# A change to a kernel

A Trainium2 kernel in raw Bass. Each change is traced through the code before it is run; then its result is given, and at the end why.

## The inputs

From the reference program:

~~~python
D_MODEL = 1024
BATCH = 1
SEQ = 2048
DEPTH = 1
DEC_BATCH = 1
DEC_SEQ = 512
PAST_LEN = 128
GRID_W = 64
ATT_HEADS = 8
ATT_HEAD_DIM = 64
D_ATT = ATT_HEADS * ATT_HEAD_DIM
WIN_ROWS = 8
WIN_COLS = 16
SSM_HEADS = 8
SSM_HEAD_DIM = 64
D_SSM = SSM_HEADS * SSM_HEAD_DIM
SSM_GROUPS = 2
D_STATE = 128
D_CONV = 5
CHUNK = 128
D_MIX = D_ATT + D_SSM
CONV_CH = D_SSM + 2 * SSM_GROUPS * D_STATE
D_IN_PROJ = 3 * D_ATT + D_SSM + CONV_CH + 2 * SSM_HEADS
D_FF = ((8 * D_MODEL + 3 * 256 - 1) // (3 * 256)) * 256
EPS = 1e-6
kernel_name = 'hymba_natten_ssd_encoder'
_drawn_inputs = setup_inputs
def setup_inputs(seed: int = 0) -> dict:
    key = jax.random.key(seed)
    ks = jax.random.split(key, 24)
    f32 = jnp.float32
    L = DEPTH
    def nrm(k, shape, scale):
        return jax.random.normal(k, shape, f32) * scale
    def gain(k, shape):
        return 1.0 + 0.05 * jax.random.normal(k, shape, f32)
    def dt_bias(k):
        u = jax.random.uniform(k, (L, SSM_HEADS), f32)
        dt = jnp.exp(u * (math.log(0.1) - math.log(0.001)) + math.log(0.001))
        return dt + jnp.log(-jnp.expm1(-dt))
    return {
        'x_prompt': jax.random.normal(ks[0], (BATCH, SEQ, D_MODEL), f32),
        'x_sample': jax.random.normal(ks[1], (DEC_BATCH, DEC_SEQ, D_MODEL), f32),
        'norm1_w': gain(ks[2], (L, D_MODEL)),
        'w_in': nrm(ks[3], (L, D_MODEL, D_IN_PROJ), D_MODEL ** -0.5),
        'q_norm_w': gain(ks[4], (L, ATT_HEAD_DIM)),
        'k_norm_w': gain(ks[5], (L, ATT_HEAD_DIM)),
        'rpb': nrm(ks[6], (L, ATT_HEADS, 2 * WIN_ROWS - 1, 2 * WIN_COLS - 1), 0.1),
        'conv_w': nrm(ks[7], (L, D_CONV, CONV_CH), D_CONV ** -0.5),
        'conv_b': nrm(ks[8], (L, CONV_CH), 0.01),
        'dt_bias_f': dt_bias(ks[9]),
        'dt_bias_b': dt_bias(ks[10]),
        'A_log_f': jnp.log(jax.random.uniform(ks[11], (L, SSM_HEADS), f32, 1.0, 16.0)),
        'A_log_b': jnp.log(jax.random.uniform(ks[12], (L, SSM_HEADS), f32, 1.0, 16.0)),
        'D_skip': gain(ks[13], (L, SSM_HEADS)),
        'ssm_norm_w': gain(ks[14], (L, D_SSM)),
        'w_out': nrm(ks[15], (L, D_MIX, D_MODEL), D_MIX ** -0.5),
        'norm2_w': gain(ks[16], (L, D_MODEL)),
        'w_gate': nrm(ks[17], (L, D_MODEL, D_FF), D_MODEL ** -0.5),
        'w_up': nrm(ks[18], (L, D_MODEL, D_FF), D_MODEL ** -0.5),
        'w_down': nrm(ks[19], (L, D_FF, D_MODEL), D_FF ** -0.5),
    }
def setup_inputs(seed=0):
    import zlib
    import numpy as np
    out = dict(_drawn_inputs(seed))
    spreads = {}
    factors = {'q_norm_w': 8.0, 'k_norm_w': 8.0, 'rpb': 6.425, 'conv_b': 6.035, 'D_skip': 6.128}
    for name, (base, spread) in spreads.items():
        noise = np.random.default_rng([zlib.crc32(name.encode()), seed]).standard_normal(out[name].shape)
        drawn = base * np.exp(spread * noise) if base else spread * noise
        out[name] = __import__('jax').numpy.asarray(drawn.astype(out[name].dtype))
    for name, factor in factors.items():
        out[name] = (out[name] * factor).astype(out[name].dtype)
    return out
~~~

## The kernel

This version passes the check below. Parts that the changes do not touch are left out, as marked.

~~~python
from contextlib import ExitStack, contextmanager
import concourse.bass as bass
from concourse import mybir
ALU = mybir.AluOpType
ACT = mybir.ActivationFunctionType
AX_X = mybir.AxisListType.X
F32 = mybir.dt.float32
F32R = mybir.dt.float32r
BF16 = mybir.dt.bfloat16
P = 128
D_MODEL = 1024
D_FF = 2816
TB = 512
SEQ, DEC_SEQ = 2048, 512
T = SEQ + DEC_SEQ
NTB = T // TB
KD = D_MODEL // P
KF = D_FF // P
TT = TB // P
HEADS = 8
HEAD = 64
D_ATT = HEADS * HEAD
D_SSM = HEADS * HEAD
# ... lines 24 to 49 left out
def split_products(pe, out, w_hi, w_lo, x_hi, x_lo, first, last, resumed=False):
    pe.matmul(out, w_hi, x_hi, start=first, stop=False, skip_group_check=resumed)
    pe.matmul(out, w_hi, x_lo, start=False, stop=False, skip_group_check=resumed)
    return pe.matmul(out, w_lo, x_hi, start=False, stop=last, skip_group_check=resumed)
def in_proj_phase(nc, x, w_in, cols, qk_w, bias_pad, copies, ident_dram, w_ffn, w_down, q_s, k_s, v_s, z_s, dtT, xbcT, xcT,
                  w_ops, wd_ops):
    SLOTS = 12
# ... lines 57 to 61 left out
    KH = KD // 2
    KX = CONV_CH // P
    HALO = D_CONV // 2
    CB = 4
    LAST_CONVS = (3, 3, 2, 2, 3, 1, 2, 0)
    OPS = 7
    with ExitStack() as ctx:
        def sb(name, shape, dt=F32):
            return ctx.enter_context(nc.sbuf_tensor("i_" + name, shape, dt))
        sem = ctx.enter_context(phase_semaphores(nc, "i_"))
        def some(name, n):
            return [sem(f"{name}{i}") for i in range(n)]
        ident = sb("ident", [P, P])
        par_cols = sb("cols", [P, KD, 8])
        qk_rows = sb("qk_rows", [P, 2, HEAD])
        q_gain = sb("q_gain", [P, HEAD])
        eps = sb("eps", [P, 1])
        raw = sb("raw", [P, 2, 2 * KD * P])
        w_hi = sb("w_hi", [P, 2, 2 * KD * P], F32R)
        w_lo = sb("w_lo", [P, 2, 2 * KD * P], F32R)
        dt_raw = sb("dt_raw", [P, KD, P])
        dt_hi = sb("dt_hi", [P, KD, P], F32R)
        dt_lo = sb("dt_lo", [P, KD, P], F32R)
        x_t = sb("x_t", [P, TT, D_MODEL])
        junk = sb("junk", [P, D_MODEL])
        x_ss = sb("x_ss", [P, TT])
        x_ln = sb("x_ln", [P, TT])
        x_rstd = sb("x_rstd", [P, TT])
        h_f = sb("h_f", [P, KD, TB])
        h_hi = sb("h_hi", [P, KD, TB], F32R)
        h_lo = sb("h_lo", [P, KD, TB], F32R)
        ev = sb("ev", [P, TT, TB])
        dt_ev = sb("dt_ev", [P, TB])
        sq = sb("sq", [P, TT, TB])
        ss = sb("ss", [P, TT, HEADS])
        ss_ln = sb("ss_ln", [P, TT, HEADS])
        rstd = sb("rstd", [P, TT, HEADS])
        cx = sb("cx", [P, CB, TB + 2 * HALO])
        cy = sb("cy", [P, CB, TB])
        co = sb("co", [P, CB, TB])
        acc = ctx.enter_context(nc.psum_tensor("i_acc", [P, TT, TB], F32))
        ps_turn = ctx.enter_context(nc.psum_tensor("i_ps_turn", [P, KD, P], F32))
# ... lines 104 to 109 left out
        const_loaded = sem("const_loaded")
# ... lines 111 to 150 left out
        def wait_slot_used(eng, tb, s):
            if s % 2 == 0 and s not in (2, 4):
                eng.wait_ge(half_done, tb * 4 + (s - 4) // 2 if s >= 6 else tb * 4)
            elif s in (2, 4):
# ... lines 155 to 162 left out
        def turn_bank(tb, u):
            if isinstance(tb, int) and tb == 0 and u % 2:
                return acc[:, 0:2].rearrange("p b (k c) -> p (b k) c", c=P)
            return ps_turn[:]
        def convs(tb, s, conv):
            if isinstance(tb, int) and tb == NTB - 1:
# ... lines 169 to 172 left out
        def xbc_col(tb):
            return tb * TB + HALO + (2 * HALO if isinstance(tb, int) and tb == NTB - 1 else 0)
        block = ctx.enter_context(nc.Block())
        @block.sync
        def _(sp):
            w_src = w_in.rearrange("(k p) c -> p k c", p=P)
            x_src = x.rearrange("(t p) d -> p t d", p=P)
            def load_x(tb, u):
                if u == 0:
                    sp.wait_ge(h_turned, TT * tb)
                sp.dma_start(x_t[:, u:u + 1], x_src[:, bass.ds(tb * TT + u, 1), :]).then_inc(x_loaded[u], 16)
            def load_slot(tb, s):
# ... lines 185 to 187 left out
                if s < 4:
                    dst = raw[:, par].rearrange("p (k c) -> p k c", k=KD)
                    src = w_src[:, :, XBC0 + 2 * P * s:XBC0 + 2 * P * (s + 1)]
                else:
                    c0, k0 = COL[s - s % 2], KH * (s % 2)
                    dst = raw[:, par].rearrange("p (k c) -> p k c", k=KH)
                    src = w_src[:, k0:k0 + KH, c0:c0 + TB]
                sp.dma_start(dst, src).then_inc(slot_loaded[par], 16)
            def load_conv(tb, j):
                b, n = j % CB, tb * (KX // CB) + j // CB
                sp.wait_ge(taps_done[b], n)
                if j == 0:
                    sp.sem_inc(xbc_seen, 1)
                    if not isinstance(tb, int) or tb < NTB - 1:
# ... lines 202 to 205 left out
                sp.dma_start(cx[:, b], xbcT[j * P:(j + 1) * P, bass.ds(xbc_col(tb) - HALO, TB + 2 * HALO)]) \
                  .then_inc(cx_loaded[b], 16)
            load_x(0, 0)
            sp.dma_start(ident[:], ident_dram).then_inc(const_loaded, 16)
            sp.dma_start(par_cols[:], cols).then_inc(const_loaded, 16)
# ... lines 211 to 216 left out
            def store_rows(tb, s, dst):
                for u in range(TT):
                    sp.wait_ge(ev_ready[u], tb * USES + USE[s - 1] + 1)
                    sp.dma_start(dst[bass.ds(tb * TB + u * P, P), :], ev[:, u]).then_inc(ev_stored[u], 16)
            def store_conv(tb, j):
                b, n = j % CB, tb * (KX // CB) + j // CB
                sp.wait_ge(co_ready[b], n + 1)
                sp.dma_start(xcT[j * P:(j + 1) * P, bass.ds(tb * TB, TB)], co[:, b]).then_inc(co_stored[b], 16)
            def store(tb, s, conv):
# ... lines 226 to 231 left out
                if s == 3:
                    sp.wait_ge(dt_loaded, 32)
                    sp.wait_ge(dt_ev_ready, tb + 1)
                    sp.dma_start(dtT[:, bass.ds(tb * TB, TB)], dt_ev[P - 2 * HEADS:P]).then_inc(dt_stored, 16)
# ... lines 236 to 261 left out
        def _(act):
            def split_slot(tb, s):
# ... lines 264 to 269 left out
                act.copy(w_hi[:, par], raw[:, par]).then_inc(slot_hi_done[par], 1)
# ... lines 271 to 291 left out
            def h_high(tb, u):
                tok = slice(u * P, (u + 1) * P)
                act.wait_ge(h_f_done, TT * tb + u + 1)
                act.copy(h_hi[:, :, tok], h_f[:, :, tok]).then_inc(h_hi_done, 1)
# ... lines 296 to 312 left out
            def head_rstd(tb, s, u):
                m = tb * 2 + (s - 9) // 2
                act.wait_ge(ss_done[u], m + 1)
                act.activation(ss_ln[:, u], ss[:, u], ACT.Ln, scale=1.0 / HEAD, bias=eps[:]).then_inc(ln_done[u], 1)
# ... lines 317 to 373 left out
            act.copy(dt_hi[:], dt_raw[:]).then_inc(dt_hi_done, 1)
            blocks(act, token_block)
        @block.vector
        def _(dve):
# ... lines 378 to 388 left out
            def gain_h(tb, u):
                dve.wait_ge(h_turned, TT * tb + u + 1)
                dve.wait_ge(h_lo_done, TT * tb)
                dve.tensor_tensor(h_f[:, :, u * P:(u + 1) * P], turn_bank(tb, u),
                                  par_cols[:, :, 0:1].broadcast_to([P, KD, P]), ALU.mult).then_inc(h_f_done, 1)
# ... lines 394 to 458 left out
            dve.wait_ge(const_loaded, 32)
# ... lines 460 to 472 left out
            dve.tensor_tensor(dt_lo[:], dt_raw[:], dt_hi[:].bitcast(F32), ALU.subtract).then_inc(dt_lo_done, 1)
# ... lines 474 to 552 left out
        def _(pe):
            def turn(tb, u):
                pe.wait_ge(xn_done, TT * tb + u + 1)
                if not isinstance(tb, int) or tb > 0:
                    pe.wait_ge(h_f_done, TT * tb + u)
                elif u > 1:
                    pe.wait_ge(h_f_done, u - 1)
                for k in range(KD):
                    last = pe.transpose(turn_bank(tb, u)[:, k], x_t[:, u, k * P:(k + 1) * P], ident[:])
                last.then_inc(h_turned, 1)
            def token_block(tb, more, conv):
                pe.wait_ge(h_lo_done, TT * (tb + 1))
                for s in range(SLOTS):
                    par = s % 2
                    pe.wait_ge(slot_lo_done[par], tb * (SLOTS // 2) + s // 2 + 1)
                    if s < 4:
                        hi = w_hi[:, par].rearrange("p (k c) -> p k c", k=KD)
                        lo = w_lo[:, par].rearrange("p (k c) -> p k c", k=KD)
                        for half in range(2):
                            ft = 2 * s + half
                            u, c = ft % 4, slice(half * P, (half + 1) * P)
                            pe.wait_ge(ev_ready[u], tb * USES + ft // 4)
                            for k in range(KD):
                                last = split_products(pe, acc[:, u], hi[:, k, c], lo[:, k, c], h_hi[:, k], h_lo[:, k],
                                                      k == 0, k == KD - 1)
                            last.then_inc(acc_ready[u], 1)
                    if s == 3:
                        pe.wait_ge(dt_lo_done, 1)
                        pe.wait_ge(dt_ev_ready, tb)
                        for k in range(KD):
                            last = split_products(pe, ps_dt[:], dt_hi[:, k], dt_lo[:, k], h_hi[:, k], h_lo[:, k],
                                                  k == 0, k == KD - 1)
                        last.then_inc(dt_ready, 1)
                    if s >= 4:
                        kh = s % 2
                        hi = w_hi[:, par].rearrange("p (k c) -> p k c", k=KH)
                        lo = w_lo[:, par].rearrange("p (k c) -> p k c", k=KH)
                        for u in range(TT):
                            tok = slice(u * P, (u + 1) * P)
                            if kh == 0:
                                pe.wait_ge(ev_ready[u], tb * USES + USE[s])
                            for k in range(KH):
                                last = split_products(pe, acc[:, u], h_hi[:, kh * KH + k, tok], h_lo[:, kh * KH + k, tok],
# ... lines 596 to 604 left out
            pe.wait_ge(const_loaded, 32)
# ... lines 606 to 608 left out
class ScanOperands:
    def __init__(self, nc, ctx, sem):
        def sb(name, shape, dt=F32):
            return ctx.enter_context(nc.sbuf_tensor("c_" + name, shape, dt))
        self.area = sb("area", [P, T])
        self.dt_t = self.area[0:2 * HEADS]
        self.ident = sb("ident", [P, P])
# ... lines 616 to 620 left out
        self.const_loaded = sem("const_loaded")
        self.dt_loaded = sem("dt_loaded")
def attention_phase(nc, q_s, k_s, v_s, copies, masks, ident_dram, mixT, scan, scan_sources):
    NT = 20
    COLT = 4
    BANDS = NT // COLT
    NTOK = T // P
# ... lines 628 to 636 left out
    FIRST_GROUP_AT = {3 * g + 1: g for g in range(BANDS)}
    MASK0, MASKS = HEAD, 48
    BR, BC = 16, 48
    with ExitStack() as ctx:
        def sb(name, shape, dt=F32):
            return ctx.enter_context(nc.sbuf_tensor("a_" + name, shape, dt))
        sem = ctx.enter_context(phase_semaphores(nc, "a_"))
        def some(name, n):
            return [sem(f"{name}{i}") for i in range(n)]
        ident = sb("ident", [P, P])
        qa = [sb(f"qa{i}", [P, T], F32R) for i in range(2)]
        qb = [sb(f"qb{i}", [P, T], F32R) for i in range(2)]
        ka = [sb(f"ka{i}", [P, T], F32R) for i in range(2)]
        kb = [sb(f"kb{i}", [P, T], F32R) for i in range(2)]
        v = sb("v", [P, 2, COLT * KG, HEAD])
        q_raw = sb("q_raw", [P, 2, NTOK, 2, HEAD])
        k_raw = sb("k_raw", [P, 2, NTOK, 2, HEAD])
        bias = sb("bias", [P, 2, BR, BC])
        prob = sb("prob", [P, 4, TB])
        probT = sb("probT", [P, 2, TT, P])
        top = sb("top", [P, 4])
        neg_top = sb("neg_top", [P, 4])
        total = sb("total", [P, 2, COLT])
        inv = sb("inv", [P, 2, COLT])
        one = sb("one", [P, 1])
        o_tok = sb("o_tok", [P, NT, 2, HEAD])
        outT = sb("outT", [P, T])
        ps_s = [ctx.enter_context(nc.psum_tensor(f"a_ps_s{i}", [P, TB], F32)) for i in range(2)]
        ps_p = [ctx.enter_context(nc.psum_tensor(f"a_ps_p{i}", [P, TT, P], F32)) for i in range(2)]
        ps_q = ctx.enter_context(nc.psum_tensor("a_ps_q", [P, TT, P], F32))
        ps_k = ctx.enter_context(nc.psum_tensor("a_ps_k", [P, TT, P], F32))
        ps_o = [ctx.enter_context(nc.psum_tensor(f"a_ps_o{i}", [P, COLT, P], F32)) for i in range(2)]
        const_loaded = sem("const_loaded")
        masks_set = some("masks_set", 2)
        qk_loaded = some("qk_loaded", 2)
        first_loaded = some("first_loaded", BANDS)
        v_loaded = some("v_loaded", 2)
        bias_loaded = some("bias_loaded", 2)
        qa_high = sem("qa_high")
        q_turned = sem("q_turned")
        k_turned = sem("k_turned")
        qa_out = sem("qa_out")
        qb_out = sem("qb_out")
        ka_out = sem("ka_out")
        kb_out = sem("kb_out")
        scored = sem("scored")
        score_seen = sem("score_seen")
# ... lines 684 to 694 left out
        o_stored = some("o_stored", BANDS)
        def wait(eng, s, n):
            if not isinstance(n, int) or n > 0:
# ... lines 698 to 703 left out
        def number(head):
            return 2 * head[0] + head[1]
# ... lines 706 to 717 left out
            if first and head[1] == 0:
                return None
            return ((head[0], 0) if head[1] == 1 else (head[0] - 1, 1)), a - lag + NT
        block = ctx.enter_context(nc.Block())
        @block.sync
        def _(sp):
            q_src = q_s.rearrange("(t p) d -> p t d", p=P)
            k_src = k_s.rearrange("(t p) d -> p t d", p=P)
            v_src = v_s.rearrange("(m r c) d -> r c m d", r=4, c=GRID_W)
            skewed = copies[BIAS_SKEW:BIAS_SKEW + 16 * (PITCH - 1)].rearrange("(j x) -> j x", j=16)
            def load_qk(head):
                d = bass.ds(number(head) * HEAD, HEAD)
                for twin in range(2):
                    sp.dma_start(q_raw[:, head[1], :, twin], q_src[:, :, d]).then_inc(qk_loaded[head[1]], 16)
                    sp.dma_start(k_raw[:, head[1], :, twin], k_src[:, :, d]).then_inc(qk_loaded[head[1]], 16)
            def load_bias(head):
                for i in range(8):
                    at = bass.ds(number(head) * (PR * PC) + (7 - i) * PC, BR * PC)
                    src = skewed[:, at].rearrange("j (r c) -> j r c", c=PC)[:, :, 0:BC]
                    sp.dma_start(bias[16 * i:16 * i + 16, head[1]], src).then_inc(bias_loaded[head[1]], 16)
            def load_v(head):
                d = bass.ds(number(head) * HEAD, HEAD)
                for c in range(COLT):
                    for r in range(4):
                        sp.dma_start(v[32 * r:32 * r + 32, head[1], c * KG:(c + 1) * KG],
                                     v_src[r, COL[c]:COL[c] + 32, :, d]).then_inc(v_loaded[head[1]], 16)
            for g in range(BANDS):
                t = slice(g * TT, (g + 1) * TT)
                for twin in range(2):
                    sp.dma_start(q_raw[:, 0, t, twin], q_src[:, t, 0:HEAD]).then_inc(first_loaded[g], 16)
                    sp.dma_start(k_raw[:, 0, t, twin], k_src[:, t, 0:HEAD]).then_inc(first_loaded[g], 16)
                if g == 0:
                    sp.dma_start(ident[:], ident_dram).then_inc(const_loaded, 16)
            load_qk((0, 1))
            load_bias((0, 0))
            load_v((0, 0))
            load_bias((0, 1))
            load_v((0, 1))
            with sp.Fori(0, HEADS // 2 - 1) as i:
                for par in range(2):
                    head = (i, par)
                    sp.wait_ge(q_turned, BANDS * (number(head) + 1))
                    sp.wait_ge(k_turned, BANDS * (number(head) + 1))
                    load_qk((i + 1, par))
                    sp.wait_ge(topped, NT * (number(head) + 1))
                    load_bias((i + 1, par))
                    sp.wait_ge(weighed, NT * (number(head) + 1))
                    load_v((i + 1, par))
            dt_src, const_srcs = scan_sources
            sp.dma_start(scan.dt_t, dt_src).then_inc(scan.dt_loaded, 16)
            for tile, src in zip((scan.ident, scan.ident_bf, scan.upper, scan.masks, scan.rows, scan.gain), const_srcs):
                sp.dma_start(tile[:], src).then_inc(scan.const_loaded, 16)
        @block.gpsimd
        def _(pool):
            def twin_q_high(head, g):
                n, cols = BANDS * number(head) + g, slice(g * TB, (g + 1) * TB)
                wait(pool, scored, NT * (number(head) - 1))
                pool.wait_ge(qa_high, n + 1)
                high = qa[head[1]][0:HEAD, cols].bitcast(F32)
                pool.tensor_tensor(qb[head[1]][0:HEAD, cols], high, one[0:HEAD].broadcast_to([HEAD, TB]), ALU.mult).then_inc(qb_out, 1)
            def pair(i, first, last):
                for par in range(2):
                    if not (last and par == 1):
                        for g in range(BANDS):
# ... lines 782 to 788 left out
            for g in range(BANDS):
                twin_q_high((0, 0), g)
            pairs(pool, pair)
            for b in range(BANDS):
                pool.wait_ge(o_stored[b], 16 * HEADS // 2)
        @block.vector
        def _(dve):
            def out_q_low(head, g):
                n, cols, low = BANDS * number(head) + g, slice(g * TB, (g + 1) * TB), slice(HEAD, 2 * HEAD)
                dve.wait_ge(q_turned, n + 1)
                dve.wait_ge(qa_high, n + 1)
                side = qa[head[1]][low, cols].rearrange("p (t i j) -> p t i j", t=COLT, i=8)
                dve.tensor_tensor(side, by_tile(ps_q[low]), side.bitcast(F32), ALU.subtract).then_inc(qa_out, 1)
            def out_k_low(head, g):
                n, cols = BANDS * number(head) + g, slice(g * TB, (g + 1) * TB)
                wait(dve, scored, NT * (number(head) - 1))
                dve.wait_ge(ka_out, n + 1)
                dve.tensor_tensor(kb[head[1]][0:HEAD, cols], ps_k[0:HEAD].rearrange("p t c -> p (t c)"),
                                  ka[head[1]][0:HEAD, cols].bitcast(F32), ALU.subtract).then_inc(kb_out, 1)
            def add_bias(head, a):
                G, b, c = NT * number(head) + a, a // COLT, a % COLT
# ... lines 810 to 821 left out
            def negate(head, a):
                G = NT * number(head) + a
# ... lines 824 to 826 left out
            def invert(head, b):
                B, s = BANDS * number(head) + b, band_slot(head, b)
                dve.wait_ge(exped, COLT * (B + 1))
                dve.reciprocal(inv[:, s], total[:, s]).then_inc(inverted, 1)
            def out_band(head, b):
                B, s = BANDS * number(head) + b, band_slot(head, b)
                dve.wait_ge(weighed, COLT * (B + 1))
                dve.wait_ge(inverted, B + 1)
                wait(dve, o_turned, BANDS * head[0] + b + 1 - BANDS)
                dve.tensor_tensor(o_tok[:, COLT * b:COLT * (b + 1), head[1]], ps_o[s][:, :, 0:HEAD],
                                  inv[:, s].unsqueeze(2).broadcast_to([P, COLT, HEAD]), ALU.mult).then_inc(o_out, 1)
            def put(i, b):
                dve.wait_ge(o_turned, BANDS * i + b + 1)
# ... lines 840 to 861 left out
            for g in range(BANDS):
# ... lines 863 to 866 left out
            put(end[0], BANDS - 2)
            invert(end, BANDS - 1)
            out_band(end, BANDS - 1)
            put(end[0], BANDS - 1)
        @block.scalar
        def _(act):
            def out_q_high(head, g):
                n, cols = BANDS * number(head) + g, slice(g * TB, (g + 1) * TB)
                wait(act, scored, NT * (number(head) - 1))
                act.wait_ge(q_turned, n + 1)
                act.copy(qa[head[1]][:, cols].rearrange("p (t i j) -> p t i j", t=COLT, i=8), by_tile(ps_q[:])) \
                   .then_inc(qa_high, 1)
            def out_k(head, g):
                n, cols = BANDS * number(head) + g, slice(g * TB, (g + 1) * TB)
                wait(act, scored, NT * (number(head) - 1))
                act.wait_ge(k_turned, n + 1)
                act.copy(ka[head[1]][:, cols], ps_k[:].rearrange("p t c -> p (t c)")).then_inc(ka_out, 1)
            def exp(head, a):
                G, n, s, c = NT * number(head) + a, COUNT[a // COLT] * P, band_slot(head, a // COLT), a % COLT
                act.wait_ge(biased, G + 1)
                if c == 0:
                    wait(act, inverted, BANDS * number(head) + a // COLT - 1)
                act.activation(prob[:, a % 4, 0:n], prob[:, a % 4, 0:n], ACT.Exp, bias=neg_top[:, a % 4:a % 4 + 1],
                               accum_out=total[:, s, c:c + 1]).then_inc(exped, 1)
            def out_p(head, a):
                G, n = NT * number(head) + a, COUNT[a // COLT]
# ... lines 893 to 895 left out
            def store(head, b):
                act.wait_ge(t_out, BANDS * head[0] + b + 1)
                act.dma_start(mixT[bass.ds(head[0] * P, P), b * TB:(b + 1) * TB], outT[:, b * TB:(b + 1) * TB]) \
# ... lines 899 to 916 left out
            for g in range(BANDS):
                out_q_high((0, 0), g)
                out_k((0, 0), g)
            pairs(act, pair)
            end = (HEADS // 2 - 1, 1)
            for a in range(NT - LAG_TURN, NT):
                out_p(end, a)
            store(end, BANDS - 2)
            store(end, BANDS - 1)
        @block.tensor
        def _(pe):
            def turn_q(head, g):
                n = BANDS * number(head) + g
                if isinstance(head[0], int) and head == (0, 0):
                    pe.wait_ge(first_loaded[g], 64)
                elif g == 0:
                    pe.wait_ge(qk_loaded[head[1]], 64 * (head[0] + head[1]))
                wait(pe, qa_out, n)
                for t in range(TT):
                    last = pe.transpose(ps_q[:, t], q_raw[:, head[1], g * TT + t].rearrange("p s d -> p (s d)"), ident[:])
                last.then_inc(q_turned, 1)
            def turn_k(head, g):
                n = BANDS * number(head) + g
                wait(pe, ka_out, n)
                wait(pe, kb_out, n)
                for t in range(TT):
                    last = pe.transpose(ps_k[:, t], k_raw[:, head[1], g * TT + t].rearrange("p s d -> p (s d)"), ident[:])
                last.then_inc(k_turned, 1)
            def scores(head, a):
                G, b, c, par = NT * number(head) + a, a // COLT, a % COLT, head[1]
                if a == 0:
                    pe.wait_ge(masks_set[par], 32)
                    for s in (qa_out, qb_out, ka_out, kb_out):
                        pe.wait_ge(s, BANDS * (number(head) + 1))
                wait(pe, topped, G - 1)
                rows = slice(4 * FIRST[b], 4 * (FIRST[b] + COUNT[b]))
                cols = slice(COL[c], COL[c] + 32)
# ... lines 954 to 961 left out
            def turn_p(head, a):
                G = NT * number(head) + a
                pe.wait_ge(exped, G + 1)
                wait(pe, p_out, G - 1)
                for j in range(COUNT[a // COLT]):
                    last = pe.transpose(ps_p[a % 2][:, j], prob[:, a % 4, j * P:(j + 1) * P], ident[:])
                last.then_inc(p_turned, 1)
            def weigh(head, a):
                G, b, c, par = NT * number(head) + a, a // COLT, a % COLT, head[1]
                if a == 0:
                    pe.wait_ge(v_loaded[par], 16 * 16 * (head[0] + 1))
                if c == 0:
                    wait(pe, o_out, BANDS * number(head) + b - 1)
                    if par == 1 and b > 1:
                        pe.wait_ge(t_out, BANDS * head[0] + b - 1)
                    elif par == 0 and b < 2:
                        wait(pe, t_out, BANDS * head[0] + b + 4 - BANDS)
                pe.wait_ge(p_out, G + 1)
                for j in range(COUNT[b]):
                    last = pe.matmul(ps_o[band_slot(head, b)][:, c, 0:HEAD], probT[:, a % 2, j],
                                     v[:, par, c * KG + FIRST[b] + j], start=j == 0, stop=j == COUNT[b] - 1)
                last.then_inc(weighed, 1)
            def turn_o(i, b):
                pe.wait_ge(o_out, BANDS * (2 * i + 1) + b + 1)
                for t in range(COLT):
                    last = pe.transpose(ps_o[band_slot((i, 1), b)][:, t], o_tok[:, COLT * b + t].rearrange("p s d -> p (s d)"), ident[:])
# ... lines 988 to 1008 left out
            pe.wait_ge(const_loaded, 16)
            for g in range(BANDS):
# ... lines 1011 to 1015 left out
            turn_o(end[0], BANDS - 2)
# ... lines 1017 to 1019 left out
            turn_o(end[0], BANDS - 1)
def ssd_phase(nc, xcT, z_s, pick, mixT, scan):
# ... lines 1022 to 1027 left out
    GW = GH * HEAD
    A_, NB, E_, DT, CD, W_ = (H2 * i for i in range(6))
    KX, KB = D_SSM // P, GROUPS
    with ExitStack() as ctx:
        def sb(name, shape, dt=F32):
            return ctx.enter_context(nc.sbuf_tensor("s_" + name, shape, dt))
# ... lines 1034 to 1036 left out
        dt_t, ident, ident_bf, upper, masks, rows, gain = (scan.dt_t, scan.ident, scan.ident_bf, scan.upper, scan.masks,
# ... lines 1038 to 1046 left out
        def heads(x):
            return x.rearrange("p (h d) -> p h d", d=HEAD)
        def by_head(x, n=HEAD):
            return x.unsqueeze(2).broadcast_to([P, x.shape[1], n])
        const_loaded, dt_loaded = scan.const_loaded, scan.dt_loaded
        picks_loaded = sem("picks_loaded")
        sums_moved = sem("sums_moved")
        with ExitStack() as ctx1:
            def sb1(name, shape, dt=F32):
                return ctx1.enter_context(nc.sbuf_tensor("s1_" + name, shape, dt))
            def ps1(name, shape):
                return ctx1.enter_context(nc.psum_tensor("s1_" + name, shape, F32))
# ... lines 1059 to 1116 left out
            with nc.Block() as block:
                @block.sync
                def _(sp):
                    src = xcT.rearrange("(k p) t -> p k t", p=P)
                    with sp.Fori(0, PAIRS) as i:
                        c = sp.snap(NCH - 1 - 2 * i)
                        for par in range(2):
                            sp.wait_ge(const_loaded, 16 * 6)
# ... lines 1125 to 1135 left out
                def _(dve):
# ... lines 1137 to 1150 left out
                    dve.wait_ge(const_loaded, 16 * 6)
# ... lines 1152 to 1212 left out
                def _(act):
                    u, na, s, z, p, v = (t[:] for t in tmp)
                    act.preload_act_table_set(LOG_EXP)
                    act.wait_ge(const_loaded, 16 * 6)
# ... lines 1217 to 1225 left out
                    def out_x(i, par, c):
# ... lines 1227 to 1230 left out
                        act.copy(sums_bf[0:H2, bass.ds(c * P, P)], ps_b[par][0:H2, KB]).then_inc(sum_high_done[par], 1)
                    def out_s(i, par, c):
                        act.wait_ge(sum_rest_done[par], i + 1)
                        act.copy(sum_mid[:, bass.ds(c * P, P)], sum_rest[:, par]).then_inc(sum_mid_done[par], 1)
# ... lines 1235 to 1238 left out
                def _(pool):
# ... lines 1240 to 1247 left out
                    def next_a(i, par, c):
                        if not isinstance(i, int) or i > 0:
                            pool.wait_ge(x_turned[par], i)
                        pool.tensor_copy(a_now[:, par].unsqueeze(2), a_f_b[:, :, at(c)]).then_inc(a_ready[par], 1)
                    next_a(0, 0, NCH - 1)
                    pool.wait_ge(tables_made, 1)
                    def pair(i, last):
                        c = NCH - 1 - 2 * i if last else pool.snap(NCH - 1 - 2 * i)
                        for par in range(2):
# ... lines 1257 to 1266 left out
                            pool.tensor_tensor(sum_low[:, bass.ds((c - par) * P, P)], sum_rest[:, par],
                                               sum_mid[:, bass.ds((c - par) * P, P)], ALU.subtract).then_inc(sum_low_done[par], 1)
# ... lines 1269 to 1272 left out
                def _(pe):
                    pe.wait_ge(const_loaded, 16 * 6)
# ... lines 1275 to 1309 left out
        with ExitStack() as ctx2:
            def sb2(name, shape, dt=F32):
                return ctx2.enter_context(nc.sbuf_tensor("s2_" + name, shape, dt))
            def ps2(name, shape):
                return ctx2.enter_context(nc.psum_tensor("s2_" + name, shape, F32))
# ... lines 1315 to 1379 left out
            with nc.Block() as block:
                @block.sync
                def _(sp):
# ... lines 1383 to 1393 left out
                    def store(i, par):
                        sp.wait_ge(t_out, chunk(i, par) + 1)
                        sp.dma_start(dst[:, K0:, bass.ds(chunk(i, par) * P, P)], gT[:, par]).then_inc(g_stored[par], 16)
# ... lines 1397 to 1412 left out
                def _(dve):
                    def mix(i, par):
# ... lines 1415 to 1420 left out
                        dve.tensor_tensor(decay[:, par, 0], decay[:, par, 0],
                                          cb[:, par, 0].unsqueeze(1).broadcast_to([P, GH, P]), ALU.mult).then_inc(m_done[0], 1)
# ... lines 1423 to 1463 left out
                def _(pool):
                    def mix(i, par):
# ... lines 1466 to 1471 left out
                        pool.tensor_tensor(decay[:, par, 2], decay[:, par, 2],
                                           cb[:, par, 1].unsqueeze(1).broadcast_to([P, GH, P]), ALU.mult).then_inc(m_done[1], 1)
                    def step(now, after, later, before):
# ... lines 1475 to 1480 left out
                        pool.wait_ge(const_loaded, 16 * 6)
# ... lines 1482 to 1492 left out
                def _(act):
                    def decays(i, par, quarters):
                        c = chunk(i, par)
                        act.wait_ge(y_ready[par], i)
                        for q in quarters:
                            if q == 0:
# ... lines 1499 to 1501 left out
                                act.copy(tab_c[:, par:par + 1], tab[:, bass.ds(c, 1), 0:NTAB]).then_inc(tab_done, 1)
# ... lines 1503 to 1605 left out
def out_proj_phase(nc, mixT, w_out, x, norm_w, ident_dram, x1, h_ops):
    PAIRS = T // P // 2
    BANKS = D_MODEL // TB
    KH = KD // 2
    with ExitStack() as ctx:
        def sb(name, shape, dt=F32):
            return ctx.enter_context(nc.sbuf_tensor("o_" + name, shape, dt))
# ... lines 1613 to 1615 left out
        ident = sb("ident", [P, P])
# ... lines 1617 to 1619 left out
        w_hi = sb("w_hi", [P, KD, D_MODEL], F32R)
        w_lo = sb("w_lo", [P, KD, D_MODEL], F32R)
# ... lines 1622 to 1635 left out
        const_loaded = sem("const_loaded")
# ... lines 1637 to 1667 left out
        def _(sp):
# ... lines 1669 to 1676 left out
            for k in range(KD):
                sp.dma_start(w_raw[:, k], w_src[:, k]).then_inc(w_loaded[k], 16)
                if k == 1:
                    sp.dma_start(ident[:], ident_dram).then_inc(const_loaded, 16)
                    sp.dma_start(gain[:], norm_w).then_inc(const_loaded, 16)
# ... lines 1682 to 1686 left out
        def _(act):
# ... lines 1688 to 1710 left out
            for k in range(KD):
                act.wait_ge(w_loaded[k], 16)
                act.copy(w_hi[:, k], w_raw[:, k]).then_inc(w_hi_done, 1)
            steps(act, step)
        @block.vector
        def _(dve):
# ... lines 1717 to 1720 left out
            def add_x(i, par):
# ... lines 1722 to 1724 left out
                for b in range(BANKS):
                    c = slice(b * TB, (b + 1) * TB)
# ... lines 1727 to 1732 left out
            def out_turned(i, par):
# ... lines 1734 to 1737 left out
                dve.tensor_tensor(h2[:, par], ps_turn[par][:], gain[:].unsqueeze(2).broadcast_to([P, KD, P]), ALU.mult) \
# ... lines 1739 to 1763 left out
            for k in range(KD):
                dve.wait_ge(w_hi_done, k + 1)
                dve.tensor_tensor(w_lo[:, k], w_raw[:, k], w_hi[:, k].bitcast(F32), ALU.subtract).then_inc(w_lo_done, 1)
            dve.wait_ge(const_loaded, 32)
# ... lines 1768 to 1771 left out
        def _(pool):
# ... lines 1773 to 1775 left out
            def store_h2(i, par):
                cols = slice(i * P, (i + 1) * P)
# ... lines 1778 to 1797 left out
        def _(pe):
            def products(i, par):
                pe.wait_ge(mix_lo_done[par], i + 1)
                pe.wait_ge(x1_made[par], BANKS * i)
                for k in range(KD):
                    if isinstance(i, int) and i == par == 0:
                        pe.wait_ge(w_lo_done, k + 1)
                    for b in range(BANKS):
                        c = slice(b * TB, (b + 1) * TB)
                        last = split_products(pe, acc[par][:, b], mix_hi[:, par, k], mix_lo[:, par, k],
                                              w_hi[:, k, c], w_lo[:, k, c], k == 0, k == KD - 1)
                last.then_inc(acc_ready[par], 1)
            def turn(i, par):
                pe.wait_ge(xn_done[par], i + 1)
                pe.wait_ge(h2_made[par], i)
                for k in range(KD):
                    last = pe.transpose(ps_turn[par][:, k], xn[:, par, k * P:(k + 1) * P], ident[:])
                last.then_inc(turned[par], 1)
            def step(now, after, before):
                products(*now)
                if before:
                    turn(*before)
            pe.wait_ge(const_loaded, 32)
            steps(pe, step)
            turn(PAIRS - 1, 1)
def ffn_up_phase(nc, h_ops, w_ffn, w_ops, hid_ops):
    KH = KD // 2
    SLOTS = 7
    RING = 2 * SLOTS
    LAG = 4
    BLOCK_N = (448, 448, 384)
    BLOCK_AT = (0, 448, 896)
    NB = 448
    BANK = (0, 1, 2, 3, 0, 2, 3)
    QUARTER = {0: 1, 4: 2, 5: 3}
    SUM = {1: 1, 2: 2, 3: 0, 6: 3}
    C11, C12, C21, C22 = range(4)
    with ExitStack() as ctx:
        def sb(name, shape, dt=F32):
            return ctx.enter_context(nc.sbuf_tensor("u_" + name, shape, dt))
        sem = ctx.enter_context(phase_semaphores(nc, "u_"))
        def some(name, n):
            return [sem(f"{name}{i}") for i in range(n)]
        h_hi = sb("h_hi", [P, SLOTS, KH, NB], F32R)
        h_lo = sb("h_lo", [P, SLOTS, KH, NB], F32R)
        w_hi = sb("w_hi", [P, RING, KH * P], F32R)
        w_lo = sb("w_lo", [P, RING, KH * P], F32R)
        w_raw = sb("w_raw", [P, 2 * len(QUARTER), KH * P])
        u2 = sb("u2", [P, 2, NB])
        u3 = sb("u3", [P, 2, NB])
        gate = sb("gate", [P, 4, NB])
        hid = sb("hid", [P, 4, NB])
# ... lines 1850 to 1852 left out
        first_loaded = some("first_loaded", KH)
# ... lines 1854 to 1872 left out
        def wait(eng, s, n):
            if not isinstance(n, int) or n > 0:
# ... lines 1875 to 1883 left out
        def weights(n):
# ... lines 1885 to 1887 left out
            return w_lo[:, n].bitcast(F32)
# ... lines 1889 to 1892 left out
        def _(sp):
# ... lines 1894 to 1900 left out
            def load_h(b, j):
                n = BLOCK_N[b]
                sp.dma_start(h_lo[:, j, :, 0:n].bitcast(F32), h_ops[j, :, :, BLOCK_AT[b]:BLOCK_AT[b] + n]) \
                  .then_inc(h_loaded[j], 16)
            def put(g, j, tile):
                b, i = g // FP, g % FP
                n = BLOCK_N[b]
                return sp.dma_start(hid_ops[j, i, :, BLOCK_AT[b]:BLOCK_AT[b] + n], tile[:, 0:n])
# ... lines 1909 to 1917 left out
            for k in range(KH):
                sp.dma_start(h_lo[:, 0, k].bitcast(F32), h_ops[0, :, k, 0:NB]).then_inc(first_loaded[k], 16)
# ... lines 1920 to 1942 left out
        def _(act):
            def split_w(g, n):
                act.wait_ge(w_loaded[n], 16 * (g + 1))
                act.copy(w_hi[:, n], weights(n)).then_inc(w_hi_done, 1)
            def split_h(b, j):
                n = BLOCK_N[b]
                act.wait_ge(h_loaded[j], 16 * (b + (j > 0)))
                act.copy(h_hi[:, j, :, 0:n], h_lo[:, j, :, 0:n].bitcast(F32)).then_inc(h_hi_done, 1)
            def split_first():
                for k in range(KH):
                    act.wait_ge(first_loaded[k], 16)
                    act.copy(h_hi[:, 0, k], h_lo[:, 0, k].bitcast(F32)).then_inc(first_hi_done, 1)
# ... lines 1955 to 2117 left out
def ffn_down_phase(nc, hid_ops, w_down, wd_ops, x1, y):
    SLOTS = 7
    RING = 10
# ... lines 2121 to 2128 left out
    with ExitStack() as ctx:
        def sb(name, shape, dt=F32):
            return ctx.enter_context(nc.sbuf_tensor("d_" + name, shape, dt))
        sem = ctx.enter_context(phase_semaphores(nc, "d_"))
        def some(name, n):
            return [sem(f"{name}{i}") for i in range(n)]
        raw = sb("raw", [P, RING, 2 * TB])
# ... lines 2136 to 2171 left out
        def _(sp):
            def load(n):
# ... lines 2174 to 2183 left out
                sp.dma_start(raw[:, r, 0:TB], src).then_inc(loaded[r], 16)
                sp.dma_start(raw[:, r, TB:TB + w], hid_ops[j, k, :, first * P:first * P + w]).then_inc(loaded[r], 16)
# ... lines 2186 to 2209 left out
        def _(act):
            def split(n):
# ... lines 2212 to 2216 left out
                act.copy(hi[:, r, 0:TB + w], raw[:, r, 0:TB + w]).then_inc(hi_done, 1)
# ... lines 2218 to 2344 left out
def kernel(**inputs):
# ... lines 2346 to 2360 left out
    arrays = dict(
# ... lines 2362 to 2366 left out
        ident=np.eye(P, dtype=np.float32), ident_bf=np.eye(P).astype(mybir.dt.np(BF16)),
# ... lines 2368 to 2378 left out
~~~

## The check

Each version is built for the chip and then run in the instruction-level simulator with its race detector on. The run must end, and the outputs must be finite and agree with the reference within bounds. A version can fail by a data race, a semaphore race, a deadlock, NaN or inf, wrong values, a read of memory that it has not written, or a refusal by the build. The simulator fills memory that was never written with NaN and refuses most reads of bytes that still belong to an earlier tile. The race detector takes semaphore waits and drains, with what follows from them, as order. Queue order serves between TensorE's matmuls and transposes, except in the row-tile case below; on another engine it does not order a compute instruction's write after an earlier compute instruction's read, whatever the distance. It also counts as data races, when nothing orders them, two engines on one PSUM bank and 32-partition quadrant, reads included; two matmuls from different row tiles of one tiling mode into one bank and quadrant; and two Pool instructions in which different Q7 cores both read or both write the same 16 partitions, the cores being counted from each operand's start partition. A wait on an engine's compute instruction covers its earlier compute instructions. Most reads of SBUF or PSUM bytes last written under another tensor's name are refused, padding included.

## Change 1, to the kernel above

~~~diff
--- before.py
+++ after.py
@@ -649,8 +649,8 @@
         ka = [sb(f"ka{i}", [P, T], F32R) for i in range(2)]
         kb = [sb(f"kb{i}", [P, T], F32R) for i in range(2)]
         v = sb("v", [P, 2, COLT * KG, HEAD])
-        q_raw = sb("q_raw", [P, 2, NTOK, 2, HEAD])
-        k_raw = sb("k_raw", [P, 2, NTOK, 2, HEAD])
+        q_raw = sb("q_raw", [P, NTOK, 2 * HEAD])
+        k_raw = sb("k_raw", [P, NTOK, 2 * HEAD])
         bias = sb("bias", [P, 2, BR, BC])
         prob = sb("prob", [P, 4, TB])
         probT = sb("probT", [P, 2, TT, P])
@@ -668,8 +668,7 @@
         ps_o = [ctx.enter_context(nc.psum_tensor(f"a_ps_o{i}", [P, COLT, P], F32)) for i in range(2)]
         const_loaded = sem("const_loaded")
         masks_set = some("masks_set", 2)
-        qk_loaded = some("qk_loaded", 2)
-        first_loaded = some("first_loaded", BANDS)
+        qk_loaded = some("qk_loaded", BANDS)
         v_loaded = some("v_loaded", 2)
         bias_loaded = some("bias_loaded", 2)
         qa_high = sem("qa_high")
@@ -725,11 +724,10 @@
             k_src = k_s.rearrange("(t p) d -> p t d", p=P)
             v_src = v_s.rearrange("(m r c) d -> r c m d", r=4, c=GRID_W)
             skewed = copies[BIAS_SKEW:BIAS_SKEW + 16 * (PITCH - 1)].rearrange("(j x) -> j x", j=16)
-            def load_qk(head):
-                d = bass.ds(number(head) * HEAD, HEAD)
-                for twin in range(2):
-                    sp.dma_start(q_raw[:, head[1], :, twin], q_src[:, :, d]).then_inc(qk_loaded[head[1]], 16)
-                    sp.dma_start(k_raw[:, head[1], :, twin], k_src[:, :, d]).then_inc(qk_loaded[head[1]], 16)
+            def load_qk(i, g):
+                t, d = slice(g * TT, (g + 1) * TT), bass.ds(i * 2 * HEAD, 2 * HEAD)
+                sp.dma_start(q_raw[:, t], q_src[:, t, d]).then_inc(qk_loaded[g], 16)
+                sp.dma_start(k_raw[:, t], k_src[:, t, d]).then_inc(qk_loaded[g], 16)
             def load_bias(head):
                 for i in range(8):
                     at = bass.ds(number(head) * (PR * PC) + (7 - i) * PC, BR * PC)
@@ -741,24 +739,20 @@
                     for r in range(4):
                         sp.dma_start(v[32 * r:32 * r + 32, head[1], c * KG:(c + 1) * KG],
                                      v_src[r, COL[c]:COL[c] + 32, :, d]).then_inc(v_loaded[head[1]], 16)
+            sp.dma_start(ident[:], ident_dram).then_inc(const_loaded, 16)
             for g in range(BANDS):
-                t = slice(g * TT, (g + 1) * TT)
-                for twin in range(2):
-                    sp.dma_start(q_raw[:, 0, t, twin], q_src[:, t, 0:HEAD]).then_inc(first_loaded[g], 16)
-                    sp.dma_start(k_raw[:, 0, t, twin], k_src[:, t, 0:HEAD]).then_inc(first_loaded[g], 16)
-                if g == 0:
-                    sp.dma_start(ident[:], ident_dram).then_inc(const_loaded, 16)
-            load_qk((0, 1))
+                load_qk(0, g)
             load_bias((0, 0))
             load_v((0, 0))
             load_bias((0, 1))
             load_v((0, 1))
             with sp.Fori(0, HEADS // 2 - 1) as i:
+                for g in range(BANDS):
+                    sp.wait_ge(q_turned, BANDS * number((i, 1)) + g + 1)
+                    sp.wait_ge(k_turned, BANDS * number((i, 1)) + g + 1)
+                    load_qk(i + 1, g)
                 for par in range(2):
                     head = (i, par)
-                    sp.wait_ge(q_turned, BANDS * (number(head) + 1))
-                    sp.wait_ge(k_turned, BANDS * (number(head) + 1))
-                    load_qk((i + 1, par))
                     sp.wait_ge(topped, NT * (number(head) + 1))
                     load_bias((i + 1, par))
                     sp.wait_ge(weighed, NT * (number(head) + 1))
@@ -925,22 +919,22 @@
             store(end, BANDS - 1)
         @block.tensor
         def _(pe):
+            def twice(raw, head, t):
+                return raw[:, t, head[1] * HEAD:(head[1] + 1) * HEAD].unsqueeze(1).broadcast_to([P, 2, HEAD])
             def turn_q(head, g):
                 n = BANDS * number(head) + g
-                if isinstance(head[0], int) and head == (0, 0):
-                    pe.wait_ge(first_loaded[g], 64)
-                elif g == 0:
-                    pe.wait_ge(qk_loaded[head[1]], 64 * (head[0] + head[1]))
+                if head[1] == 0:
+                    pe.wait_ge(qk_loaded[g], 32 * (head[0] + 1))
                 wait(pe, qa_out, n)
                 for t in range(TT):
-                    last = pe.transpose(ps_q[:, t], q_raw[:, head[1], g * TT + t].rearrange("p s d -> p (s d)"), ident[:])
+                    last = pe.transpose(ps_q[:, t], twice(q_raw, head, g * TT + t), ident[:])
                 last.then_inc(q_turned, 1)
             def turn_k(head, g):
                 n = BANDS * number(head) + g
                 wait(pe, ka_out, n)
                 wait(pe, kb_out, n)
                 for t in range(TT):
-                    last = pe.transpose(ps_k[:, t], k_raw[:, head[1], g * TT + t].rearrange("p s d -> p (s d)"), ident[:])
+                    last = pe.transpose(ps_k[:, t], twice(k_raw, head, g * TT + t), ident[:])
                 last.then_inc(k_turned, 1)
             def scores(head, a):
                 G, b, c, par = NT * number(head) + a, a // COLT, a % COLT, head[1]
~~~

### Trace

1. The hunks in order.
 - Hunk 1: `q_raw` and `k_raw` go from `[P, 2, NTOK, 2, HEAD]` to `[P, NTOK, 2 * HEAD]`.
 - Hunk 2: `qk_loaded` becomes five semaphores, one per band; `first_loaded` is removed.
 - Hunk 3: `load_qk(head)` becomes `load_qk(i, g)`, which moves one band of both heads of a pair.
 - Hunk 4: the prologue loads `ident` first, then five bands. In the `Fori`, five pairs of waits on `q_turned` and `k_turned` precede the loads, ahead of the bias and `v` loads.
 - Hunk 5: PE gets `twice`, a broadcast view; `turn_q` waits on `qk_loaded[g]` only when `head[1] == 0`; both turns take `twice(...)` as input.

2. Shapes and space. The old tile took 2·20·2·64·4 = 20480 bytes per partition, the new one 20·128·4 = 10240. Two tiles shrink by 20480 bytes together, so space cannot run out. Five semaphores replace 2 + 5 = 7, also a reduction.

3. DMA operands. `q_src` is `[p, t, d]`. For g = 4, `t = slice(16, 20)` ends exactly at NTOK = 2560/128 = 20. Column range `i*128 .. i*128+128` for i = 3 is 384..512 = D_ATT, in bounds. Destination `q_raw[:, t]` is `[128, 4, 128]` and the source is `[128, 4, 128]`. Head (i, 0) has number 2i, hence source columns 128i..128i+63, landing in 0..63; head (i, 1) lands in 64..127. `twice` reads `head[1] * HEAD`, so each head gets its own columns.

4. Values after the transpose. The old data had two copies of the same 64 columns, flattened to 128 columns. The new view is `[P, 64]`, `unsqueeze(1)` gives `[P, 1, 64]`, broadcast gives `[P, 2, 64]` walked s then d: the same sequence 0..63, 0..63. The transposed PSUM tile therefore has q in partitions 0..63 and again in 64..127, as `out_q_low` with `low = slice(HEAD, 2 * HEAD)` and `out_k_low` with `ps_k[0:HEAD]` expect.

5. Is that view a legal TensorE input? The partition dimension is dim 0, unchanged in step (one row). The later dims are element steps 0 and 1 within a row. The Trainium skill describes an operand as a start address with step/count pairs, and a later dim of step 0 stays inside the partition. The element count is 128, so the transposed output has 128 partitions, like `ps_q[:, t]`. The dtype is F32 throughout and the output is fp32 in PSUM. The fast-weight-load conditions do not apply to fp32. What remains is whether the builder of `transpose` insists on a two-dimensional input; its checks are not printed, and the old line flattened its input with `rearrange`. A step of 0 cannot be flattened, so this is the point where the printed lines leave a residue. No printed rule refuses it.

6. Semaphore count on `qk_loaded[g]`. `load_qk(0, g)` adds 16 + 16 = 32. Head (0, 0), band g waits for 32·1 = 32: both DMAs full. In trip i = 0, `load_qk(1, g)` brings it to 64; head (1, 0) waits 32·2 = 64. In the last trip i = 2, `load_qk(3, g)` brings 128; head (3, 0) waits 128. `Fori(0, HEADS // 2 - 1)` runs three trips, so the total is exact.

7. Can increments of the next pair meet an earlier wait? SP issues `load_qk(i + 1, g)` after `q_turned >= BANDS * number((i, 1)) + g + 1`. For i = 0, g = 0 this is 5 + 1 = 6, which is the increment of head (0, 1) band 0. PE passed the wait for head (0, 0) band 0 before that turn in program order. So when further increments can start, the wait of value 32 is over. The two DMAs that share one semaphore are only awaited by their full sum, so the partial-count warning of the Trainium skill on shared DMA semaphores does not bite.

8. Is `q_raw` overwritten while being read? The last reader of band g of pair i is the turn of head (i, 1), band g. Its increment sits on the last of four transposes, and matmuls complete in program order by the Trainium skill, so it covers the earlier three and head (i, 0)'s turns. Likewise `k_raw` through `k_turned`. Middle trip i = 1, g = 2: wait 5·3 + 2 + 1 = 18, being heads 0, 1 and 2 complete (15) plus bands 0..2 of head 3. Correct.

9. Does head (i, 1) read before its data is there? It has no wait. Its bytes arrived with the same DMAs that head (i, 0), band g waited for on the same PE queue. `turn_k` has no load wait either; it leans on `turn_q` of the same band coming first. Formerly, for heads after the first, the `g == 0` wait covered all bands; now each band's wait must precede its `turn_k`. The calls inside the pair are left out. For the first head the old `first_loaded[g]` wait also covered K band by band with `turn_k` unguarded, so the prologue already has that order; `FIRST_GROUP_AT` gives a single position per group for head (0, 1). Nothing printed places `turn_k(g)` before `turn_q(g)`.

10. Deadlock. SP in trip i now waits for all of head (i, 1)'s turns before loading bias for (i + 1, 0). `FIRST_GROUP_AT = {1: 0, 4: 1, 7: 2, 10: 3, 13: 4}` indicates the next head is turned within the 20 tiles of the current one, so head (i, 1) is turned during head (i, 0). Those turns depend on `qa_out`, `ka_out`, `kb_out`, themselves gated by `scored` of 20·(number − 1), i.e. the head before the current one. For trip 0, bias and v of (0, 0) and (0, 1) were already issued in the prologue. Nothing in the cycle needs a load still behind SP's wait.

11. Later trips. Trip i ends on `weighed >= 20·(2i + 2)`, the last tile of head (i, 1), which finishes with a lag in head (i + 1, 0). By then `bias` and `v` for (i + 1, 0) were issued earlier in trip i, and `q_raw` for pair i + 1 at its start. PE in head (i + 1, 0) needs turns of (i + 1, 1), which use loaded bytes. `load_v((i + 1, 1))` then follows, before SP waits for the turns of (i + 1, 1), which do not need that `v`. At head (i, 1), turns of (i + 1, 0) need `load_qk(i + 1, g)`, issued after turns that finished in head (i, 0). No cycle forms.

12. Prologue: `ident` still adds 16 to `const_loaded`, and PE waits for 16. `first_loaded` in attention has no printed user left; the users in the FFN phase have their own list.

13. Weighing. Counts, overwrite order, data layout and progress all close. The riskiest new access is the three-dimensional, zero-step input to `pe.transpose`, legal by element count and in-partition steps though the builder's shape check is unseen. The riskiest reuse, `sp.dma_start(q_raw[:, t], ...)` over pair i, is closed by the waits on `q_turned` and `k_turned` at `BANDS * number((i, 1)) + g + 1`. The forecast is a pass, with a build refusal as the main alternative.

Verdict before the run: it passes the check (chance of passing: 82 in 100).

### Result

The version was refused by the build.

~~~text
AssertionError: matmul: the stationary operand (lhsT) lowers to [[2560, 128], [0, 2], [1, 64]], which must be a [K, M] pattern with exactly one free dimension (got 3 dims including the partition dim); slice or rearrange lhsT so its free dims merge (the compiler back end: "RHS AP can only have one free dimension")
  line 2307, in build: attention_phase(nc, q_s, k_s, v_s, copies, masks, ident, mixT, scan,
  line 920, in attention_phase: @block.tensor
  line 1005, in _: turn_q((0, 0), g)
  line 930, in turn_q: last = pe.transpose(ps_q[:, t], twice(q_raw, head, g * TT + t), ident[:])
~~~

## Trying a fix

The build refuses the first call `turn_q((0, 0), g)`. Its stationary operand is `twice(q_raw, head, g * TT + t)`. The partition step 2560 is one row, 20 * 128 elements; `[0, 2]` comes from `broadcast_to`, and `[1, 64]` is one head. After 64 columns the walk returns to the start, so the two free dims cannot merge into one step. The old twin copies lay side by side and did merge. The change's `twice` lines set it off; step 5 left exactly this check open. The repair must fill both PSUM halves with one free dim per stationary operand. Two transposes of the same 64 columns, into partitions 0 to 63 and 64 to 127, do so and keep the single loaded copy. `turn_k` has the same slip on `k_raw` and gets the same cure.

~~~diff
--- before.py
+++ after.py
@@ -920,6 +920,9 @@
         @block.tensor
         def _(pe):
-            def twice(raw, head, t):
-                return raw[:, t, head[1] * HEAD:(head[1] + 1) * HEAD].unsqueeze(1).broadcast_to([P, 2, HEAD])
+            def turn_twice(out, raw, head, t):
+                for s in range(2):
+                    last = pe.transpose(out[s * HEAD:(s + 1) * HEAD, t % TT], raw[:, t, head[1] * HEAD:(head[1] + 1) * HEAD],
+                                        ident[:])
+                return last
             def turn_q(head, g):
                 n = BANDS * number(head) + g
@@ -928,5 +931,5 @@
                 wait(pe, qa_out, n)
                 for t in range(TT):
-                    last = pe.transpose(ps_q[:, t], twice(q_raw, head, g * TT + t), ident[:])
+                    last = turn_twice(ps_q, q_raw, head, g * TT + t)
                 last.then_inc(q_turned, 1)
             def turn_k(head, g):
@@ -935,5 +938,5 @@
                 wait(pe, kb_out, n)
                 for t in range(TT):
-                    last = pe.transpose(ps_k[:, t], twice(k_raw, head, g * TT + t), ident[:])
+                    last = turn_twice(ps_k, k_raw, head, g * TT + t)
                 last.then_inc(k_turned, 1)
             def scores(head, a):
~~~

Each stationary operand is now `[128, 64]` with one free dim, and the two outputs together write all 128 partitions. Both transposes use all 128 rows, so no second row tile enters the bank. The increment stays on the last of eight transposes, so every semaphore count holds. The new risk is an fp32 transpose whose output starts at partition 64, together with left-out calls that might order a `turn_k` before its `turn_q`. Both look smaller than the chance of a pass. Chance of passing: 85 in 100.

The patched version was refused by the build.

~~~text
DOES NOT COMPILE: (Matmult: I-7387)Source Kernel "kernel:"File "kernel.py",line 924 [INTERNAL_ERROR] [NCC_IBIR151] PSUM partition on transpose matrix multiplication outputs must be 0, got partition 64 instead!
[cut]
~~~

### A second try, on top of the first

The first fault is gone: the builder now takes the stationary operands. The patch fell short further on, in its own second output. The back end wants partition 0 for a transpose's output and got 64. The 64 is `s * HEAD` for `s = 1`, in the `pe.transpose` of `turn_twice`; the rest of the message is cut. It names transpose outputs only. The repair has to fill partitions 64 to 127 without transpose mode. An ordinary `pe.matmul` with the same 64 columns stationary and `ident` moving computes `raw.T @ ident`, which is the same block, and by the Trainium skill its start partition picks the column tile. `start=True, stop=True` makes each a group of its own. The lower half stays a transpose at partition 0. `turn_q` and `turn_k` share the helper, so both are mended.

~~~diff
--- before.py
+++ after.py
@@ -921,8 +921,7 @@
         def _(pe):
             def turn_twice(out, raw, head, t):
-                for s in range(2):
-                    last = pe.transpose(out[s * HEAD:(s + 1) * HEAD, t % TT], raw[:, t, head[1] * HEAD:(head[1] + 1) * HEAD],
-                                        ident[:])
-                return last
+                cols = raw[:, t, head[1] * HEAD:(head[1] + 1) * HEAD]
+                pe.transpose(out[0:HEAD, t % TT], cols, ident[:])
+                return pe.matmul(out[HEAD:2 * HEAD, t % TT], cols, ident[:], start=True, stop=True)
             def turn_q(head, g):
                 n = BANDS * number(head) + g
~~~

The only transpose output now starts at partition 0, and the matmul writes the other 64 partitions. Its sums are one value times 1 plus zeros, so the values stay within the bounds. Both instructions use all 128 rows, and the last matmul still carries the increment. The risks left are a further build rule on fp32 matmuls at partition 64 and a left-out order of turns; the message gives no sign of either. Chance of passing: 84 in 100.

The patched version passed the check.

The run confirms that both rules are met: one free dim per stationary operand, and transpose output at partition 0. The patch cures the fault for the check. The halved tiles, paired loads and waits of change 1 stay. It adds one instruction per tile: a turn now issues eight where it issued four. The second try said that the repair has to avoid transpose mode for partitions 64 to 127; that was too strong, since one transpose of two adjacent copies, as before the change, fills them from an output that starts at partition 0. The left-out order of turns, a guessed risk in the forecasts, raised no failure; the patched version was not run on a chip.

## Why change 1 failed

The deciding rule is the builder's, stated in its message: the stationary operand must have exactly one free dim once its free dims are merged. By the arithmetic of the walk, two free dims with counts above 1 merge only if the outer step equals the inner count times the inner step, here 64 · 1. Before the change, the twin copies in SBUF had outer step 64, so `rearrange("p s d -> p (s d)")` gave one run of 128. The first try met a second rule, the back end's, on where a transpose's output starts; an ordinary fp32 matmul is not held to it.

On a chip. The build refuses this version, so no program exists and nothing reaches a chip.

The trace in hindsight. Step 5 went wrong. It reached the right operand and noted that "A step of 0 cannot be flattened", then closed with "No printed rule refuses it", and step 13 called the input "legal by element count". It treated the input as a generic TensorE operand with several step/count pairs, and did not ask which role the data has.

The Trainium skill's TensorE page gives `out = in.T @ identity` for a transpose and `lhsT.T @ rhs` for a matmul, so `in` is the stationary side. The printed code pointed at the stricter form: both old turns flattened an already contiguous pair, and the weight operands `hi[:, k, c]` and `h_hi[:, kh * KH + k, tok]` each have one free dim.

Step 4's element order was right but settled only the values. The patched version keeps the changed loads, waits and the 32, 64 and 128 on `qk_loaded`, and it passed, which agrees with steps 6 to 11 on that protocol.

To carry over. When a change gives `pe.transpose` or the stationary side of `pe.matmul` a new view, write out its step/count pairs and check that the free dims merge into one; a broadcast of step 0 placed outside a contiguous run does not merge. For any fp32 `pe.transpose`, check also that its output starts at PSUM partition 0.
